# A change to a kernel

A Trainium2 kernel in raw Bass. Each change is traced through the code before it is run; then its result is given, and at the end why.

## The inputs

From the reference program:

~~~python
D_MODEL = 2048
BATCH = 1
SEQ = 256
DEPTH = 1
RET_HEADS = 8
RET_DK = 128
RET_DV = 256
RET_CHUNK = 128
ROPE_BASE = 10000.0
MOBA_HEADS = 16
MOBA_HD = 128
MOBA_BLOCK = 256
MOBA_TOPK = 3
MOBA_Q_CHUNK = 64
D_FF = 5632
CONV_WIDTH = 3
NORM_EPS = 1e-6
GN_EPS = 1e-5
RET_QK_W = RET_HEADS * RET_DK
RET_V_W = RET_HEADS * RET_DV
MOBA_W = MOBA_HEADS * MOBA_HD
IN_SPLITS = (RET_QK_W, RET_QK_W, RET_V_W, RET_V_W, MOBA_W, MOBA_W, MOBA_W, D_MODEL, D_MODEL)
IN_WIDTH = sum(IN_SPLITS)
IN_OFFSETS = [int(o) for o in np.cumsum(IN_SPLITS)[:-1]]
kernel_name = "hybrid_retention_moba_convffn_block"
_drawn_inputs = setup_inputs
def setup_inputs(seed: int = 0) -> dict:
    key = jax.random.key(seed)
    ks = jax.random.split(key, 18)
    f32 = jnp.float32
    L, D = DEPTH, D_MODEL
    def nrm(k, shape, scale):
        return jax.random.normal(k, shape, f32) * scale
    return {
        "x": nrm(ks[0], (BATCH, SEQ, D), 1.0),
        "c": nrm(ks[1], (BATCH, D), 1.0),
        "ada_w": nrm(ks[2], (L, D, 6 * D), 0.01),
        "ada_b": nrm(ks[3], (L, 6 * D), 0.01),
        "mix_norm_pre": 1.0 + nrm(ks[4], (L, D), 0.05),
        "mix_norm_post": 1.0 + nrm(ks[5], (L, D), 0.05),
        "w_in": nrm(ks[6], (L, D, IN_WIDTH), D ** -0.5),
        "ret_w_o": nrm(ks[7], (L, RET_V_W, D), RET_V_W ** -0.5),
        "moba_w_o": nrm(ks[8], (L, MOBA_W, D), MOBA_W ** -0.5),
        "w_out": nrm(ks[9], (L, D, D), D ** -0.5),
        "ffn_norm_pre": 1.0 + nrm(ks[10], (L, D), 0.05),
        "ffn_norm_post": 1.0 + nrm(ks[11], (L, D), 0.05),
        "ffn_w_up": nrm(ks[12], (L, D, 2 * D_FF), D ** -0.5),
        "ffn_conv_w": nrm(ks[13], (L, CONV_WIDTH, 2 * D_FF), CONV_WIDTH ** -0.5),
        "ffn_conv_b": nrm(ks[14], (L, 2 * D_FF), 0.01),
        "ffn_w_down": nrm(ks[15], (L, D_FF, D), D_FF ** -0.5),
    }
def setup_inputs(seed=0):
    import zlib
    import numpy as np
    out = dict(_drawn_inputs(seed))
    spreads = {}
    factors = {'ffn_conv_b': 7.379}
    for name, (base, spread) in spreads.items():
        noise = np.random.default_rng([zlib.crc32(name.encode()), seed]).standard_normal(out[name].shape)
        drawn = base * np.exp(spread * noise) if base else spread * noise
        out[name] = __import__('jax').numpy.asarray(drawn.astype(out[name].dtype))
    for name, factor in factors.items():
        out[name] = (out[name] * factor).astype(out[name].dtype)
    return out
~~~

## The kernel

This version passes the check below. Parts that the changes do not touch are left out, as marked.

~~~python
import math
from contextlib import ExitStack
import numpy as np
import concourse.bass as bass
from concourse import mybir
F32 = mybir.dt.float32
F32R = mybir.dt.float32r
ALU = mybir.AluOpType
ACT = mybir.ActivationFunctionType
AX = mybir.AxisListType
P = 128
SEQ, D = 256, 2048
T = SEQ // P
KT = D // P
RET_HEADS, RET_DK, RET_DV = 8, 128, 256
MOBA_HEADS, MOBA_HD = 16, 128
D_FF = 5632
NORM_EPS, GN_EPS = 1e-6, 1e-5
ROPE_BASE = 10000.0
NC = 512
# ... lines 21 to 44 left out
G_OUT = G_MOBAO + 4
G_UP = G_OUT + 4
X2_SCALED = ((0, 0, 4 * SEQ), (1, 0, 2 * SEQ), (1, 2 * SEQ, 4 * SEQ), (0, 4 * SEQ, 5 * SEQ), (1, 4 * SEQ, D), (0, 5 * SEQ, D))
X2_PARTS = ((0, 0, D // 2), (0, D // 2, D), (1, 0, D // 2), (1, D // 2, 3 * D // 4), (1, 3 * D // 4, D))
# ... lines 49 to 54 stand in the diff
def hybrid_block(nc, x, c, ada_w, ada_b, mix_norm_pre, mix_norm_post, w_in, ret_w_o, moba_w_o, w_out,
                 ffn_norm_pre, ffn_norm_post, ffn_w_up, ffn_conv_w, ffn_conv_b, ffn_w_down,
                 identity, rope_cos, rope_sin, causal, decay_dram, out):
# ... lines 58 to 60 left out
    def sem(name):
        return ctx.enter_context(nc.semaphore(name))
# ... lines 63 to 71 left out
    with ctx:
# ... lines 73 to 75 left out
        lhs = sb("lhs", [P, KT, 2 * SEQ], F32R)
# ... lines 77 to 103 left out
        squares = sb("squares", [P, T, 4])
        mean_sq = sb("mean_sq", [P, T])
        rstd = sb("rstd", [P, T])
# ... lines 107 to 109 left out
        x_sb, gate_b = m["x_sb"], m["gate_b"]
# ... lines 111 to 154 left out
        gain_b, y_gain, gT, g_lhs = m["gain_b"], m["y_gain"], m["gT"], m["g_lhs"]
        diag1, diag2 = m["diag1"], m["diag2"]
        h_pad, h_conv, h_low, a_act = m["h_pad"], m["h_conv"], m["h_low"], m["a_act"]
        ps = ctx.enter_context(nc.psum_tensor("ps", [P, 8, NC], F32))
# ... lines 159 to 165 left out
        high_ready = sem("high_ready")
        split_ready = sem("split_ready")
# ... lines 168 to 173 stand in the diff
        consts_in = sem("consts_in")
        ident_in = sem("ident_in")
# ... lines 176 to 180 left out
        norm_sum = sem("norm_sum")
        norm_mean = sem("norm_mean")
        root_loaded = sem("root_loaded")
        norm_root = sem("norm_root")
# ... lines 185 to 243 left out
        y_squared = sem("y_squared")
        y_gained = sem("y_gained")
# ... lines 246 to 251 stand in the diff
        x2_scaled = sem("x2_scaled")
        mod2 = sem("mod2")
# ... lines 254 to 261 left out
        y2_done = sem("y2_done")
        y2_summed = sem("y2_summed")
        y2_mean = sem("y2_mean")
        y2_root = sem("y2_root")
        y2_inv = sem("y2_inv")
# ... lines 267 to 272 stand in the diff
        vectors = ((c[0], 0, 1), (ada_b[0, 0:2 * D], 3, 5), (mix_norm_pre[0], 1, 2), (ada_b[0, 3 * D:5 * D], 5, 7),
                   (ffn_norm_pre[0], 2, 3))
# ... lines 275 to 343 left out
        def _(sp):
            def first_ada(st, slot):
# ... lines 346 to 352 left out
                rows_, width = ada_rows(st), ada_width(st)
# ... lines 354 to 359 left out
            def first_load(n, st, pair, g):
                wait(sp, split_ready, n - 7)
# ... lines 362 to 364 left out
            for n in range(3):
                load_row(sp, n).then_inc(rows_in, 16)
            for t in range(T):
                sp.dma_start(x_sb[:, t, :], x[0, t * P:(t + 1) * P, :]).then_inc(x_in[t], 16)
# ... lines 369 to 382 left out
            def load(w, G, col):
                for b in range(4):
                    sp.wait_ge(split_ready, 8 * G - 8 + 2 * b + 2)
                    sp.dma_start(stage[:, b, :, :], w_tile(w, b, col)).then_inc(loaded[b], 16)
# ... lines 387 to 391 left out
            def load_halves(G, col):
                for b in range(4):
                    sp.wait_ge(split_ready, 8 * G - 8 + 2 * b + 2)
# ... lines 395 to 406 left out
            with sp.Fori(0, UPS) as j:
                for b in range(4):
                    sp.wait_ge(split_ready, 8 * (G_UP + j) - 8 + 2 * b + 2)
                    for half in range(2):
                        sp.dma_start(stage[:, b, :, half * 2 * P:(half + 1) * 2 * P],
                                     up[:, b * KB:(b + 1) * KB, half, bass.ds(j * 2 * P, 2 * P)]).then_inc(loaded[b], 16)
            down = ffn_w_down[0].rearrange("(k p) n -> p k n", p=P)
            with sp.Fori(0, DOWNS) as kb:
                for n in range(4):
# ... lines 416 to 427 stand in the diff
            for n, src in enumerate((mix_norm_post[0], ffn_norm_post[0], ada_b[0, 2 * D:3 * D], ada_b[0, 5 * D:6 * D])):
                pool.dma_start(post_rows[n * KT:(n + 1) * KT, :],
# ... lines 430 to 434 left out
            def chunk(j):
                for q in range(8):
# ... lines 437 to 440 left out
                    pool.dma_start(ada_ring[:, q % 4, :, :],
                                   bg[:, 2 * q:2 * q + 2, bass.ds(j * ADA_BG + 2 * D, ADA_BG)]
                                   ).then_inc(ada_in[q % 4], 16)
# ... lines 444 to 449 stand in the diff
                for t in range(T):
                    acc = ps[:, bank + t, :]
                    hi = lhs[:, kt, t * P:(t + 1) * P]
                    lo = lhs[:, kt, SEQ + t * P:SEQ + (t + 1) * P]
                    pe.matmul(acc, hi, w_high[:, slot, k, :], start=kt == 0, stop=False)
                    pe.matmul(acc, hi, w_low[:, slot, k, :], start=False, stop=False)
                    last = pe.matmul(acc, lo, w_high[:, slot, k, :], start=False, stop=kt == KT - 1)
                return last
            def product(G, parity, out_before=None, lhs_phase=None, side=None):
                for h in range(HB):
                    if h == 0 and out_before is not None:
                        pe.wait_ge(*out_before)
                    if lhs_phase is not None:
                        pe.wait_ge(lhs_ready, 8 * lhs_phase + h + 1)
# ... lines 464 to 466 left out
                    last.then_inc(used, 1)
                    if side is not None:
                        side(h)
            def product_turned(G, free, side):
                for h in range(HB):
# ... lines 472 to 482 left out
                    last.then_inc(used, 1)
# ... lines 484 to 498 left out
            def turn_x():
                pe.wait_ge(x_scaled, 2)
                for pair in range(KT // 2):
                    wait(pe, xT_ready, pair - 3)
# ... lines 503 to 510 left out
            def direct_sums(st, lo, hi):
# ... lines 512 to 516 left out
                for at in range(lo, hi):
                    k, i = divmod(at, width)
                    kt = ada_rows(st) * direct_slot(st) + k
# ... lines 520 to 545 left out
            def first_streamed(n, st, j, summed):
                for t in range(T):
# ... lines 548 to 550 left out
                    for i, pair in enumerate(FIRST_PAIRS[st]):
# ... lines 552 to 554 left out
                        for k in range(2):
                            kt, slot = 2 * pair + k, (n + i) % 4
# ... lines 557 to 723 left out
            def last_out(G, parity):
                def part(h, t):
# ... lines 726 to 734 left out
                for h in range(HB - 3):
                    pe.wait_ge(split_ready, 8 * G + h + 1)
                    part(h, 0)
                    part(h, 1).then_inc(used, 1)
# ... lines 739 to 741 left out
                last.then_inc(out_first, 1)
                for h in range(HB - 3, HB):
                    part(h, 1).then_inc(used, 1)
            last_out(G_UP - 1, (G_UP - 1) % 2)
            def turn_x2(pair, tokens=(0, 1)):
                if pair > 1:
                    pe.wait_ge(u2_even, pair - 1)
                    pe.wait_ge(u2_odd, pair - 1)
                for t in tokens:
                    pe.wait_ge(x2_scaled, scaled_by(pair, t))
# ... lines 752 to 757 stand in the diff
                for _ in range(times):
                    pe.matmul(ps[:, 0, :], ones_r[:, :], diag2[:, 0:NC], start=True, stop=True)
# ... lines 760 to 765 left out
            turn_x2(1, (0,))
            keep_busy(4)
# ... lines 768 to 775 stand in the diff
                return last
            def up_lows(h, parity):
                for kt in (2 * h, 2 * h + 1):
                    for ct in range(4):
                        last = pe.matmul(ps[:, 4 * parity + ct, 0:SEQ], w_low[:, h % 4, kt % 2, ct * P:(ct + 1) * P],
                                         lhs[:, kt, 0:SEQ], start=False, stop=False)
                return last
            def up_product(j, parity, first):
                G = G_UP + j
                for h in range(HB):
                    if h == 0:
                        if first and parity == 0:
                            pe.wait_ge(y_gained, 8)
                        elif first:
                            pe.wait_ge(gain_ready, 5)
                        else:
                            pe.wait_ge(up_sum, j - 1)
# ... lines 793 to 802 stand in the diff
                        up_high(h, parity).then_inc(used, 1)
                    if first and parity == 0 and h == 6:
                        pe.wait_ge(u2_even, KT // 2)
                        pe.wait_ge(u2_odd, KT // 2)
# ... lines 807 to 815 left out
            def down_step(kb, parity, first=False, final=False):
                G = G_DOWN + kb
                for h in range(HB):
# ... lines 819 to 835 left out
                    last.then_inc(used, 1)
# ... lines 837 to 851 left out
            for n in range(4):
# ... lines 853 to 857 left out
                last.then_inc(used, 1)
            pe.wait_ge(g_split, 2 * (DOWNS - 1) + 2)
            for t in range(T):
                for n in range(4):
                    if t == 0:
                        pe.wait_ge(split_ready, 8 * (G_DOWN + DOWNS - 1) + 4 + n + 1)
                    last_part(n, t, n, 1, True).then_inc(y2_done, 1)
        @block.scalar
        def _(act):
            def high_part(n, slot, h, load_count):
                if h % 2 == 0:
                    act.wait_ge(loaded[slot], load_count)
                wait(act, used, n - 3)
                act.activation(w_high[:, h % 4, :, :], stage[:, slot, 2 * (h % 2):2 * (h % 2) + 2, :],
                               ACT.Copy).then_inc(high_ready, 1)
# ... lines 873 to 877 left out
            def lhs_pair(phase, i, src, G_before):
                wait(act, used, 8 * G_before + i + 1)
                act.activation(lhs[:, 2 * i:2 * i + 2, 0:SEQ], src[:, 2 * i:2 * i + 2, :], ACT.Copy
                               ).then_inc(lhs_high, 1)
            def load_root_table():
                act.wait_ge(ones_set, 1)
                act.activation(spare_root[:, :], ones[:, 0:1], ACT.Sqrt).then_inc(root_loaded, 1)
# ... lines 885 to 890 stand in the diff
            act.wait_ge(cols_turned, 1)
            act.activation(c_act[:, :], ps[:, 4, 0:KT], ACT.Silu).then_inc(cols_ready, 1)
            act.activation(cols[:, :], ps[:, 4, 0:7 * KT], ACT.Copy).then_inc(cols_ready, 1)
            junk = src_b[:, 0:8, :].rearrange("p k n -> p (k n)")
            load_root_table()
            for t in range(T):
# ... lines 897 to 899 left out
                act.activation(junk, x_sb[:, t, :], ACT.Square, accum_out=squares[:, t, 0:1]).then_inc(squared, 1)
            root_of_norm(0)
            act.wait_ge(norm_inv, 1)
            act.activation(x_sb[:, 0, :], x_sb[:, 0, :], ACT.Copy, scale=rstd[:, 0:1]).then_inc(x_scaled, 1)
            for i in range(KT // 2):
                act.wait_ge(x_turned, i + 1)
                act.activation(src_a[:, 2 * i:2 * i + 2, :], ps[:, i % 4, :].rearrange("p (k n) -> p k n", k=2),
                               ACT.Copy).then_inc(xT_ready, 1)
            act.wait_ge(cols_turned, 2)
            act.activation(post_cols[:, :], ps[:, 5, 352:352 + 4 * KT], ACT.Copy).then_inc(cols_ready, 1)
            act.activation(conv_cols[:, :, :], ps[:, 5, 0:352].rearrange("p (n k) -> p n k", n=4), ACT.Copy
                           ).then_inc(cols_ready, 1)
            def keep_v(n, done, bank):
                act.wait_ge(used, done)
# ... lines 914 to 917 left out
            def first_u(st):
                act.wait_ge(scale1_ready, st + 1)
                for pair in FIRST_PAIRS[st]:
                    for kt in (2 * pair, 2 * pair + 1):
                        act.activation(src_b[:, kt, :], src_a[:, kt, :], ACT.Identity, bias=shift1[:, kt:kt + 1],
                                       scale=scale1[:, kt:kt + 1]).then_inc(u_ready, 1)
                    act.wait_ge(u_ready, 2 * pair + 2)
                    lhs_pair(0, pair, src_b, -1)
            def keep_streamed(n):
                for st, j, t in kept_before(n, (0,)):
                    if t == 0:
                        act.wait_ge(n_first, j + 1)
                    else:
                        act.wait_ge(used, FIRST_END[0, j] + 1)
                    act.activation(gate_b[:, t, j * NC:(j + 1) * NC], ps[:, 6 + t, :], ACT.Copy).then_inc(n_kept, 1)
            for n in range(8 * G_FIRST):
# ... lines 934 to 939 left out
                wait(act, used, n - 3)
# ... lines 941 to 1070 left out
            def square_y(n, t, parity):
                wait(act, y_squared, 2 * n + t)
                act.activation(gT[:, 40:42, :].rearrange("p k n -> p (k n)"), ps[:, 2 * parity + t, :], ACT.Square,
                               accum_out=squares[:, t, n:n + 1]).then_inc(y_squared, 1)
            for G in range(G_RETO, G_UP):
                phase, n = divmod(G - G_RETO + 4, 4)
                def side(h):
# ... lines 1078 to 1090 left out
                    if G_MOBAO < G <= G_OUT and h == 5:
                        k = G - 1 - G_MOBAO
                        act.wait_ge(merge_turned, k + 1)
                        act.activation(src_a[:, 4 * k:4 * k + 4, :], ps[:, 4:6, :].rearrange("p b (k n) -> p (b k) n", k=2),
                                       ACT.Copy).then_inc(merge_kept, 1)
                    if G_MOBAO < G <= G_OUT and h == 1:
                        k = G - 1 - G_MOBAO
                        act.wait_ge(gain_spread, k + 1)
                        act.activation(gain_b[:, k * NC:(k + 1) * NC], ps[:, 6, :], ACT.Copy).then_inc(gain_ready, 1)
                    if G == G_OUT and h == 5:
                        act.wait_ge(gated, 8 + 12)
                        for t in range(T):
                            act.dma_start(x_sb[:, t, :], x[0, t * P:(t + 1) * P, :]).then_inc(x_back, 16)
                    if G > G_OUT and h == 3:
                        act.wait_ge(used, 8 * G)
# ... lines 1106 to 1111 left out
            def up_side(j, par_before):
                def side(h):
                    if h == 3:
                        act.wait_ge(used, 8 * (G_UP + j))
                        wait(act, up_sum, j - 1)
                        act.activation(h_low[:, :, :], ps[:, 4 * par_before:4 * par_before + 4, SEQ:2 * SEQ],
                                       ACT.Copy).then_inc(up_low, 1)
# ... lines 1119 to 1123 left out
            def square_x2(i):
                t, lo, hi = X2_PARTS[i]
                n = i if t == 0 else i - 2
                act.wait_ge(x2_ready, i + 1)
# ... lines 1128 to 1157 stand in the diff
                if h == 0:
                    act.wait_ge(gain_spread, 5)
                    act.activation(gain_b[:, :].rearrange("p (b n) -> p b n", b=4), ps[:, 4:8, :], ACT.Copy
                                   ).then_inc(gain_ready, 1)
                up_side(1, 0)(h)
            def up_loads(j):
                return G_UP - G_FIRST + 2 * j + 2
            group(G_UP, first_up_side, up_loads(0))
            group(G_UP + 1, second_up_side, up_loads(1))
# ... lines 1167 to 1169 left out
            def g_part(kb, i, parity):
                act.wait_ge(g_ready, 2 * kb + i + 1)
                wait(act, used, 8 * (G_DOWN + kb - 1))
                act.activation(g_lhs[:, parity, 2 * i:2 * i + 2, 0:SEQ], gT[:, bass.ds(KB * kb + 2 * i, 2), :], ACT.Copy
                               ).then_inc(g_high, 1)
            def down_side(kb, parity, first=False):
                def side(h):
# ... lines 1177 to 1180 left out
                    if h in (4, 5):
                        g_part(kb + 1, h - 4, 1 - parity)
# ... lines 1183 to 1188 left out
                group(G_DOWN + 2 * i + 2, down_side(2 * i + 2, 0), down_loads(2 * i + 2))
            group(G_DOWN + DOWNS - 2, down_side(DOWNS - 2, 1), down_loads(DOWNS - 2))
# ... lines 1191 to 1196 stand in the diff
                    if half == 0:
                        act.wait_ge(loaded[n], 16 * down_loads(DOWNS - 1))
                    act.wait_ge(used, i - 3)
                    act.activation(w_high[:, n, :, :], stage[:, n, 2 * half:2 * half + 2, :], ACT.Copy
                                   ).then_inc(high_ready, 1)
            for t in range(T):
                for n in range(4):
                    i = 4 * t + n
                    act.wait_ge(y2_done, i + 1)
# ... lines 1206 to 1213 stand in the diff
                dve.wait_ge(high_ready, n + 1)
                dve.tensor_tensor(w_low[:, h % 4, :, :], stage[:, slot, 2 * (h % 2):2 * (h % 2) + 2, :],
                                  w_high[:, h % 4, :, :].bitcast(F32), ALU.subtract).then_inc(split_ready, 1)
# ... lines 1217 to 1243 left out
            def lhs_pair(phase, i, src):
                dve.wait_ge(lhs_high, 8 * phase + i + 1)
                dve.tensor_tensor(lhs[:, 2 * i:2 * i + 2, SEQ:2 * SEQ], src[:, 2 * i:2 * i + 2, :],
                                  lhs[:, 2 * i:2 * i + 2, 0:SEQ].bitcast(F32), ALU.subtract).then_inc(lhs_ready, 1)
            def mean_of_norm():
                dve.tensor_scalar(rstd[:, :], squares[:, :, 0], 1.0 / D, NORM_EPS, ALU.mult, ALU.add).then_inc(norm_mean, 1)
            def inverse_root(k):
                dve.wait_ge(norm_root, k + 1)
                dve.reciprocal(rstd[:, :], rstd[:, :]).then_inc(norm_inv, 1)
# ... lines 1253 to 1312 left out
            def rotate(n, t, bank, done):
# ... lines 1314 to 1316 left out
                half = RET_DK // 2
# ... lines 1318 to 1392 left out
            def add_low(s, first, g, p):
# ... lines 1394 to 1396 left out
                dve.tensor_tensor((qT, kT)[g][:, 2 * p:2 * p + 2, :], ps[:, 2 * p:2 * p + 2, 0:SEQ], qk_low[:, p, :, :],
                                  ALU.add).then_inc(mqk_ready, 1)
            def moba_set(s, first=False, closing=False):
                def side_of(g):
                    ret = ret_side(G_MOBA) if first and g == 0 else None
                    def side(h):
# ... lines 1403 to 1410 left out
                        if (g, h) == (3, 0):
# ... lines 1412 to 1414 left out
                            scale = 1.0 / math.sqrt(MOBA_HD)
                            dve.scalar_tensor_tensor(
                                out=p0[:, :, :], in0=ps[:, 4, :].rearrange("p (h n) -> p h n", h=SETH), scalar=scale,
                                in1=mask[:, 0:P].unsqueeze(1).broadcast_to([P, SETH, P]),
                                op0=ALU.mult, op1=ALU.add).then_inc(masked, 1)
                            dve.scalar_tensor_tensor(
                                out=p1[:, :, :], in0=ps[:, 5:7, :].rearrange("p b (h n) -> p (b h) n", h=2), scalar=scale,
                                in1=mask[:, P:3 * P].unsqueeze(1).broadcast_to([P, SETH, SEQ]),
                                op0=ALU.mult, op1=ALU.add).then_inc(masked, 1)
                        if (g, h) == (3, 1):
                            dve.wait_ge(masked, 2 * s + 2)
                            dve.tensor_reduce(row_max[:, 0:SETH], p0[:, :, :], AX.X, ALU.max).then_inc(maxed, 1)
                            dve.tensor_reduce(row_max[:, SETH:2 * SETH], p1[:, :, :], AX.X, ALU.max).then_inc(maxed, 1)
                            dve.wait_ge(maxed, 2 * s + 2)
                            dve.tensor_scalar(neg_max[:, :], row_max[:, :], -1.0, None, ALU.mult).then_inc(neg_ready, 1)
                        if (g, h) == (3, 4):
# ... lines 1431 to 1436 left out
                            dve.tensor_tensor(p1[:, :, :], p1[:, :, :],
                                              inv_sum[:, SETH:2 * SETH].unsqueeze(2).broadcast_to([P, SETH, SEQ]), ALU.mult
                                              ).then_inc(probs_ready, 1)
                        if closing and g == 3 and h >= 4:
                            lhs_pair(1, h - 4, src_a)
                    return side
                for g in range(4):
                    group(G_MOBA + 4 * s + g, side_of(g), (G_MOBA + 4 * s + g - G_FIRST, (g + 1) % 2))
            moba_set(0, first=True)
# ... lines 1446 to 1453 stand in the diff
                a = (0, 3 * KT)[which]
                dve.scalar_tensor_tensor(out=gain[:, :], in0=ada_cols[:, a:a + KT], scalar=1.0,
                                         in1=post_cols[:, (2 + which) * KT:(3 + which) * KT], op0=ALU.add, op1=ALU.add
                                         ).then_inc(gain_col, 1)
                dve.wait_ge(gain_col, 4 * which + 1)
                dve.tensor_tensor(gain[:, :], gain[:, :], post_cols[:, which * KT:(which + 1) * KT], ALU.mult
# ... lines 1460 to 1466 left out
            def diagonal(diag, n, i, tile):
                for part, column in enumerate((gain_high, gain_low)):
                    at = (2 * n + part) * NC + i * P
                    dve.tensor_scalar(diag[:, at:at + P], ident[:, :], column[:, tile:tile + 1].bitcast(F32), None,
                                      ALU.mult).then_inc(gain_diag, 1)
            for G in range(G_RETO, G_UP):
                phase, n = divmod(G - G_RETO + 4, 4)
                def side(h):
                    if h == 2 and G <= G_FIRST + ADA_CHUNKS:
                        split_chunk(G - 1 - G_FIRST, G % 2)
                    if G_RETO < G <= G_MOBAO and h == 3:
                        k = G - 1 - G_RETO
                        dve.wait_ge(used, 8 * G)
                        dve.wait_ge(gate_ready, 2 * k + 2)
                        for t in range(T):
                            a = gate_a[:, t, k * NC:(k + 1) * NC]
                            dve.tensor_tensor(a, a, ps[:, 2 * ((G - 1) % 2) + t, :], ALU.mult).then_inc(gated, 1)
                    if G_MOBAO < G <= G_OUT and h == 3:
                        k = G - 1 - G_MOBAO
                        dve.wait_ge(used, 8 * G)
                        dve.wait_ge(gateb_ready, T)
                        for t in range(T):
                            b = gate_b[:, t, k * NC:(k + 1) * NC]
                            dve.tensor_tensor(b, b, ps[:, 2 * ((G - 1) % 2) + t, :], ALU.mult).then_inc(gated, 1)
                        dve.wait_ge(gated, 8 + 3 * k + 2)
                        a = gate_a[:, :, k * NC:(k + 1) * NC]
                        dve.tensor_tensor(a, a, gate_b[:, :, k * NC:(k + 1) * NC], ALU.add).then_inc(gated, 1)
# ... lines 1494 to 1501 left out
                    if G == G_MOBAO and h == 4:
                        dve.wait_ge(ada_kept, 16 * D // ADA_BG)
# ... lines 1504 to 1509 left out
                    if G == G_OUT and h == 4:
# ... lines 1511 to 1513 left out
                        dve.scalar_tensor_tensor(out=scale2[:, :], in0=ada_cols[:, 2 * KT:3 * KT], scalar=1.0,
                                                 in1=cols[:, 6 * KT:7 * KT], op0=ALU.add, op1=ALU.add).then_inc(mod2, 1)
                        dve.wait_ge(mod2, 2)
                        dve.tensor_tensor(scale2[:, :], scale2[:, :], cols[:, 2 * KT:3 * KT], ALU.mult).then_inc(mod2, 1)
# ... lines 1518 to 1535 left out
            def up_side(j, par_before):
                def side(h):
                    if h == 3:
                        dve.wait_ge(up_low, j)
                        wait(dve, conv_step, 12 * (j - 1))
                        dve.tensor_tensor(h_pad[:, :, 2:2 + SEQ], ps[:, 4 * par_before:4 * par_before + 4, 0:SEQ],
                                          h_low[:, :, :], ALU.add).then_inc(up_sum, 1)
# ... lines 1543 to 1553 left out
                            conv(acc, c, tile, h - 4, None if h == 4 else acc).then_inc(conv_step, 1)
                    if h == 7:
                        dve.wait_ge(a_ready, j)
# ... lines 1557 to 1566 stand in the diff
                dve.reciprocal(rstd[:, t:t + 1], rstd[:, t:t + 1]).then_inc(norm_inv, 1)
                dve.wait_ge(norm_inv, k + 1)
            def add_back(i):
                t, lo, hi = X2_PARTS[i]
                dve.scalar_tensor_tensor(out=x_sb[:, t, lo:hi], in0=y_gain[:, t, lo:hi], scalar=rstd[:, t:t + 1],
                                         in1=x_sb[:, t, lo:hi], op0=ALU.mult, op1=ALU.add).then_inc(x2_ready, 1)
            def scale_row(i):
                t, lo, hi = X2_SCALED[i]
                wide = SEQ
                dve.tensor_scalar(gT[:, 0:KT, :].rearrange("p (q t) n -> p q t n", t=T)[:, lo // wide:hi // wide, t, :],
                                  x_sb[:, t, lo:hi].rearrange("p (q n) -> p q n", n=wide), rstd[:, t:t + 1], None, ALU.mult
                                  ).then_inc(x2_scaled, 1)
            def modulate_odd(i):
                dve.wait_ge(x2_turned, i + 1)
                dve.tensor_scalar(gT[:, 2 * i + 1, :], ps[:, 5 + 2 * (i % 2), 0:SEQ], scale2[:, 2 * i + 1:2 * i + 2],
# ... lines 1582 to 1617 stand in the diff
                    scale_row(3 + h)
            def second_up_side(h):
                if h == 3:
                    dve.wait_ge(x2_turned, 8)
                    dve.memset(h_pad[:, :, 0:2], 0.0).then_inc(pad_set, 1)
                up_side(1, 0)(h)
            group(G_UP, first_up_side)
            group(G_UP + 1, second_up_side)
# ... lines 1626 to 1628 left out
            def g_part(kb, i, parity):
                dve.wait_ge(g_high, 2 * kb + i + 1)
                dve.tensor_tensor(g_lhs[:, parity, 2 * i:2 * i + 2, SEQ:2 * SEQ], gT[:, bass.ds(KB * kb + 2 * i, 2), :],
                                  g_lhs[:, parity, 2 * i:2 * i + 2, 0:SEQ].bitcast(F32), ALU.subtract).then_inc(g_split, 1)
# ... lines 1633 to 1647 left out
            for half in range(2):
                for n in range(4):
                    dve.wait_ge(high_ready, 8 * G_LAST + 4 * half + n + 1)
                    dve.tensor_tensor(w_low[:, n, :, :], stage[:, n, 2 * half:2 * half + 2, :],
# ... lines 1652 to 1679 stand in the diff
    names = ["x", "c", "ada_w", "ada_b", "mix_norm_pre", "mix_norm_post", "w_in", "ret_w_o", "moba_w_o", "w_out",
             "ffn_norm_pre", "ffn_norm_post", "ffn_w_up", "ffn_conv_w", "ffn_conv_b", "ffn_w_down"]
    half = RET_DK // 2
    angle = (np.arange(SEQ, dtype=np.float32)[:, None]
             * (ROPE_BASE ** (-np.arange(half, dtype=np.float32) / half)).astype(np.float32)[None, :])
# ... lines 1685 to 1708 left out
~~~

## The check

Each version is built for the chip and then run in the instruction-level simulator with its race detector on. The run must end, and the outputs must be finite and agree with the reference within bounds. A version can fail by a data race, a semaphore race, a deadlock, NaN or inf, wrong values, a read of memory that it has not written, or a refusal by the build. The simulator fills memory that was never written with NaN and refuses most reads of bytes that still belong to an earlier tile.

## Change 1, to the kernel above

~~~diff
--- before.py
+++ after.py
@@ -49,6 +49,8 @@
 UPS = D_FF // (2 * P)
 G_DOWN = G_UP + UPS
 DOWNS = D_FF // (KB * P)
+OUT_VECTOR = ((0, 0), (0, 1), (1, 0), (1, 1), (1, 2))
+OUT_POOL = ((0, 2), (0, 3), (1, 3))
 ADA_BG = 256
 ADA_CHUNKS = 4 * D // ADA_BG
 MASKED = -1.7e38
@@ -168,6 +170,8 @@
         used = sem("used")
         lhs_high = sem("lhs_high")
         lhs_ready = sem("lhs_ready")
+        u2_first_high = sem("u2_first_high")
+        u2_first_ready = sem("u2_first_ready")
         rows_in = sem("rows_in")
         post_rows_in = sem("post_rows_in")
         x_in = [sem("x_in0"), sem("x_in1")]
@@ -246,6 +250,7 @@
         x2_ready = sem("x2_ready")
         x2_squared = sem("x2_squared")
         x2_turned = sem("x2_turned")
+        x2_turned_first = sem("x2_turned_first")
         u2_even = sem("u2_even")
         u2_odd = sem("u2_odd")
         out_first = sem("out_first")
@@ -267,6 +272,8 @@
         y2_squared = sem("y2_squared")
         y2_gained = sem("y2_gained")
         out_ready = sem("out_ready")
+        out_scaled = sem("out_scaled")
+        out_pool = sem("out_pool")
         stored = sem("stored")
         ada_line = nc.dram_tensor("ada_line", (1, ADA_BG), F32, kind="Internal").ap()
         block = ctx.enter_context(nc.Block())
@@ -416,12 +423,11 @@
                     sp.wait_ge(split_ready, 8 * (G_DOWN + kb) - 8 + 2 * n + 2)
                     sp.dma_start(stage[:, n, :, :],
                                  down[:, bass.ds(kb * KB, KB), n * NC:(n + 1) * NC]).then_inc(loaded[n], 16)
-            for t in range(T):
-                for half in range(2):
-                    sp.wait_ge(out_ready, 2 * t + half + 1)
-                    sp.dma_start(out[0, t * P:(t + 1) * P, half * D // 2:(half + 1) * D // 2],
-                                 y_gain[:, t, half * D // 2:(half + 1) * D // 2]).then_inc(stored, 16)
-            sp.wait_ge(stored, 16 * 2 * T)
+            for i, (t, q) in enumerate(OUT_VECTOR):
+                sp.wait_ge(out_ready, i + 1)
+                sp.dma_start(out[0, t * P:(t + 1) * P, q * NC:(q + 1) * NC],
+                             y_gain[:, t, q * NC:(q + 1) * NC]).then_inc(stored, 16)
+            sp.wait_ge(stored, 16 * 4 * T)
         @block.gpsimd
         def _(pool):
             pool.memset(ones[:, :], 1.0).then_inc(ones_set, 1)
@@ -444,6 +450,10 @@
             chunk(0)
             with pool.Fori(1, ADA_CHUNKS) as j:
                 chunk(j)
+            for i, (t, q) in enumerate(OUT_POOL):
+                pool.wait_ge(out_scaled, i + 1)
+                o = y_gain[:, t, q * NC:(q + 1) * NC]
+                pool.tensor_tensor(o, o, x_sb[:, t, q * NC:(q + 1) * NC], ALU.add).then_inc(out_pool, 1)
         @block.tensor
         def _(pe):
             def multiply(kt, bank, slot, k):
@@ -752,6 +762,8 @@
                     for k in range(2):
                         last = pe.transpose(ps[:, 4 + 2 * (pair % 2) + k, t * P:(t + 1) * P],
                                             gT[:, 2 * pair + t, k * P:(k + 1) * P], ident[:, :])
+                        if pair == 0 and t == 1 and k == 0:
+                            last.then_inc(x2_turned_first, 1)
                 if 1 in tokens:
                     last.then_inc(x2_turned, 1)
             def keep_busy(times):
@@ -768,8 +780,12 @@
             turn_x2(0, (1,))
             turn_x2(1, (1,))
             keep_busy(4)
-            def up_high(h, parity):
+            def up_high(h, parity, first=False):
                 for kt in (2 * h, 2 * h + 1):
+                    if first and kt == 0:
+                        pe.wait_ge(u2_first_ready, 1)
+                    if first and kt == 1:
+                        pe.wait_ge(lhs_ready, 8 * 4 + 1)
                     for ct in range(4):
                         last = pe.matmul(ps[:, 4 * parity + ct, :], w_high[:, h % 4, kt % 2, ct * P:(ct + 1) * P],
                                          lhs[:, kt, :], start=kt == 0, stop=kt == KT - 1)
@@ -793,10 +809,11 @@
                     if first and parity == 0:
                         if h < 6:
                             turn_x2(h + 2)
-                        pe.wait_ge(lhs_ready, 8 * 4 + h + 1)
+                        if h:
+                            pe.wait_ge(lhs_ready, 8 * 4 + h + 1)
                     pe.wait_ge(split_ready, 8 * G + h + 1)
                     if h % 2 == 0:
-                        up_high(h, parity)
+                        up_high(h, parity, first and parity == 0 and h == 0)
                         up_lows(h, parity).then_inc(used, 1)
                     else:
                         up_lows(h, parity)
@@ -885,6 +902,9 @@
             def root_of_norm(k, which=slice(0, T)):
                 act.wait_ge(norm_mean, k + 1)
                 act.activation(rstd[:, which], rstd[:, which], ACT.Sqrt).then_inc(norm_root, 1)
+            def root_of_row(t, part):
+                return act.activation(rstd[:, t:t + 1], squares[:, t, part:part + 1], ACT.Sqrt,
+                                      bias=mean_sq[:, t:t + 1], scale=1.0 / D)
             act.dma_start(ident[:, :], identity[:, :]).then_inc(ident_in, 16)
             for n in (3, 4):
                 load_row(act, n).then_inc(rows_in, 16)
@@ -1128,30 +1148,42 @@
                 wait(act, x2_squared, i)
                 act.activation(gT[:, 16:20, :].rearrange("p k n -> p (k n)")[:, 0:hi - lo], x_sb[:, t, lo:hi], ACT.Square,
                                accum_out=squares[:, t, n:n + 1]).then_inc(x2_squared, 1)
-            def modulate_even(i):
-                act.wait_ge(x2_turned, i + 1)
+            def modulate_even(i, turned=x2_turned):
+                act.wait_ge(turned, i + 1)
                 act.activation(gT[:, 2 * i, :], ps[:, 4 + 2 * (i % 2), 0:SEQ], ACT.Identity,
                                bias=shift2[:, 2 * i:2 * i + 1], scale=scale2[:, 2 * i:2 * i + 1]).then_inc(u2_even, 1)
             def first_up_side(h):
                 if h == 0:
                     act.wait_ge(out_first, 1)
                     square_y(3, 0, 1)
-                    root_of_norm(1, slice(0, 1))
+                    act.wait_ge(norm_mean, 2)
+                    act.wait_ge(y_squared, 7)
+                    root_of_row(0, 3).then_inc(norm_root, 1)
                     square_x2(0)
                     act.wait_ge(used, 8 * G_UP)
                     square_y(3, 1, 1)
-                    root_of_norm(2, slice(1, 2))
+                    act.wait_ge(y_squared, 8)
+                    root_of_row(1, 3).then_inc(norm_root, 1)
                     square_x2(1)
+                    act.wait_ge(norm_mean, 3)
+                    act.wait_ge(x2_squared, 2)
+                    root_of_row(0, 1).then_inc(norm_root, 1)
                     square_x2(2)
-                    root_of_norm(3, slice(0, 1))
                     square_x2(3)
                     square_x2(4)
-                    root_of_norm(4, slice(1, 2))
+                    act.wait_ge(norm_mean, 4)
+                    act.wait_ge(x2_squared, 5)
+                    root_of_row(1, 2).then_inc(norm_root, 1)
                     act.wait_ge(mod2, 3)
-                    modulate_even(0)
+                    modulate_even(0, x2_turned_first)
                 act.wait_ge(u2_even, h + 1)
-                act.wait_ge(u2_odd, h + 1)
-                lhs_pair(4, h, gT, G_UP - 1)
+                if h == 0:
+                    act.activation(lhs[:, 0, 0:SEQ], gT[:, 0, :], ACT.Copy).then_inc(u2_first_high, 1)
+                    act.wait_ge(u2_odd, 1)
+                    act.activation(lhs[:, 1, 0:SEQ], gT[:, 1, :], ACT.Copy).then_inc(lhs_high, 1)
+                else:
+                    act.wait_ge(u2_odd, h + 1)
+                    lhs_pair(4, h, gT, G_UP - 1)
                 if h < HB - 1:
                     modulate_even(h + 1)
             def second_up_side(h):
@@ -1191,6 +1223,9 @@
             act.wait_ge(root_loaded, 2)
             load_root_table()
             G_LAST = G_DOWN + DOWNS - 1
+            def scale_out(t, q):
+                o = y_gain[:, t, q * NC:(q + 1) * NC]
+                act.activation(o, o, ACT.Copy, scale=rstd[:, t:t + 1]).then_inc(out_scaled, 1)
             for half in range(2):
                 for n in range(4):
                     i = 8 * G_LAST + 4 * half + n
@@ -1206,8 +1241,21 @@
                     wait(act, y2_squared, i)
                     act.activation(gT[:, 0:2, :].rearrange("p k n -> p (k n)"), ps[:, 2 * n + t, :], ACT.Square,
                                    accum_out=squares[:, t, n:n + 1]).then_inc(y2_squared, 1)
+                    if i in (4, 5):
+                        if i == 4:
+                            act.wait_ge(y2_inv, 1)
+                            act.wait_ge(y2_gained, 4)
+                        scale_out(0, i - 2)
                 act.wait_ge(y2_mean, t + 1)
-                act.activation(rstd[:, t:t + 1], rstd[:, t:t + 1], ACT.Sqrt).then_inc(y2_root, 1)
+                act.wait_ge(y2_squared, 4 * t + 4)
+                root_of_row(t, 3).then_inc(y2_root, 1)
+            act.wait_ge(y2_inv, 2)
+            act.wait_ge(y2_gained, 8)
+            scale_out(1, 3)
+            for i, (t, q) in enumerate(OUT_POOL):
+                act.wait_ge(out_pool, i + 1)
+                act.dma_start(out[0, t * P:(t + 1) * P, q * NC:(q + 1) * NC],
+                              y_gain[:, t, q * NC:(q + 1) * NC]).then_inc(stored, 16)
         @block.vector
         def _(dve):
             def low_part(n, slot, h):
@@ -1446,8 +1494,8 @@
             with dve.Fori(1, MOBA_SETS - 1) as s:
                 moba_set(s)
             moba_set(MOBA_SETS - 1, closing=True)
-            def gain_y(n, t, parity):
-                dve.wait_ge(y_squared, 2 * n + t + 1)
+            def gain_y(n, t, parity, product_done=None):
+                dve.wait_ge(*(product_done or (y_squared, 2 * n + t + 1)))
                 dve.tensor_tensor(y_gain[:, t, n * NC:(n + 1) * NC], ps[:, 2 * parity + t, :],
                                   gain_b[:, n * NC:(n + 1) * NC], ALU.mult).then_inc(y_gained, 1)
             def gain_column(which):
@@ -1557,10 +1605,10 @@
                         dve.tensor_tensor(gT[:, bass.ds(2 * (j - 1), 2), :], a_act[:, :, :], h_conv[:, 2:4, :], ALU.mult
                                           ).then_inc(g_ready, 1)
                 return side
-            def mean_of_row(k, t, parts):
-                dve.tensor_reduce(mean_sq[:, t:t + 1], squares[:, t, 0:parts], AX.X, ALU.add).then_inc(norm_sum, 1)
+            def mean_of_rows(rows_, parts, k):
+                dve.tensor_reduce(mean_sq[:, rows_], squares[:, rows_, 0:parts], AX.X, ALU.add).then_inc(norm_sum, 1)
                 dve.wait_ge(norm_sum, k)
-                dve.tensor_scalar(rstd[:, t:t + 1], mean_sq[:, t:t + 1], 1.0 / D, NORM_EPS, ALU.mult, ALU.add
+                dve.tensor_scalar(mean_sq[:, rows_], mean_sq[:, rows_], 1.0 / D, NORM_EPS, ALU.mult, ALU.add
                                   ).then_inc(norm_mean, 1)
             def inverse_of_row(k, t):
                 dve.wait_ge(norm_root, k + 1)
@@ -1582,36 +1630,43 @@
                                   shift2[:, 2 * i + 1:2 * i + 2], ALU.mult, ALU.add).then_inc(u2_odd, 1)
             def first_up_side(h):
                 if h == 0:
+                    dve.wait_ge(y_squared, 6)
+                    mean_of_rows(slice(0, T), 3, 1)
                     dve.wait_ge(gain_ready, 4)
-                    dve.wait_ge(y_squared, 7)
-                    mean_of_row(1, 0, 4)
-                    gain_y(3, 0, 1)
+                    gain_y(3, 0, 1, (out_first, 1))
                     inverse_of_row(1, 0)
                     dve.wait_ge(y_gained, 7)
                     dve.wait_ge(x_back, 32)
                     add_back(0)
                     add_back(1)
-                    dve.wait_ge(y_squared, 8)
-                    mean_of_row(2, 1, 4)
-                    gain_y(3, 1, 1)
+                    gain_y(3, 1, 1, (used, 8 * G_UP))
+                    dve.wait_ge(x2_squared, 1)
+                    dve.tensor_scalar(mean_sq[:, 0:1], squares[:, 0, 0:1], 1.0 / D, NORM_EPS, ALU.mult, ALU.add
+                                      ).then_inc(norm_mean, 1)
                     inverse_of_row(2, 1)
                     dve.wait_ge(y_gained, 8)
                     add_back(2)
-                    dve.wait_ge(x2_squared, 2)
-                    mean_of_row(3, 0, 2)
                     add_back(3)
                     add_back(4)
                     inverse_of_row(3, 0)
                     scale_row(0)
-                    dve.wait_ge(x2_squared, 5)
-                    mean_of_row(4, 1, 3)
+                    dve.wait_ge(x2_squared, 4)
+                    mean_of_rows(slice(1, T), 2, 2)
                     inverse_of_row(4, 1)
                     scale_row(1)
                     scale_row(2)
                     dve.wait_ge(mod2, 3)
                     modulate_odd(0)
                     scale_row(3)
-                lhs_pair(4, h, gT)
+                if h == 0:
+                    dve.wait_ge(u2_first_high, 1)
+                    dve.tensor_tensor(lhs[:, 0, SEQ:2 * SEQ], gT[:, 0, :], lhs[:, 0, 0:SEQ].bitcast(F32), ALU.subtract
+                                      ).then_inc(u2_first_ready, 1)
+                    dve.wait_ge(lhs_high, 8 * 4 + 1)
+                    dve.tensor_tensor(lhs[:, 1, SEQ:2 * SEQ], gT[:, 1, :], lhs[:, 1, 0:SEQ].bitcast(F32), ALU.subtract
+                                      ).then_inc(lhs_ready, 1)
+                else:
+                    lhs_pair(4, h, gT)
                 if h < HB - 1:
                     modulate_odd(h + 1)
                 if h in (1, 2):
@@ -1652,28 +1707,28 @@
                                       w_high[:, n, :, :].bitcast(F32), ALU.subtract).then_inc(split_ready, 1)
             dve.wait_ge(g_ready, UPS)
             dve.wait_ge(gain_ready, 5)
-            def y2_gain(t, n):
-                dve.wait_ge(y2_squared, 4 * t + n + 1)
+            def y2_gain(t, n, product_done=None):
+                dve.wait_ge(*(product_done or (y2_squared, 4 * t + n + 1)))
                 dve.tensor_tensor(y_gain[:, t, n * NC:(n + 1) * NC], ps[:, 2 * n + t, :],
                                   gain_b[:, n * NC:(n + 1) * NC], ALU.mult).then_inc(y2_gained, 1)
             for t in range(T):
                 for n in range(3):
                     y2_gain(t, n)
-                dve.wait_ge(y2_squared, 4 * t + 4)
-                dve.tensor_reduce(mean_sq[:, t:t + 1], squares[:, t, :], AX.X, ALU.add).then_inc(y2_summed, 1)
+                dve.wait_ge(y2_squared, 4 * t + 3)
+                dve.tensor_reduce(mean_sq[:, t:t + 1], squares[:, t, 0:3], AX.X, ALU.add).then_inc(y2_summed, 1)
                 dve.wait_ge(y2_summed, t + 1)
-                dve.tensor_scalar(rstd[:, t:t + 1], mean_sq[:, t:t + 1], 1.0 / D, NORM_EPS, ALU.mult, ALU.add
+                dve.tensor_scalar(mean_sq[:, t:t + 1], mean_sq[:, t:t + 1], 1.0 / D, NORM_EPS, ALU.mult, ALU.add
                                   ).then_inc(y2_mean, 1)
-                y2_gain(t, 3)
+                y2_gain(t, 3, (y2_done, 4 * t + 4))
                 dve.wait_ge(y2_root, t + 1)
                 dve.reciprocal(rstd[:, t:t + 1], rstd[:, t:t + 1]).then_inc(y2_inv, 1)
                 dve.wait_ge(y2_inv, t + 1)
                 dve.wait_ge(y2_gained, 4 * t + 4)
-                for half in range(2):
-                    o = y_gain[:, t, half * D // 2:(half + 1) * D // 2]
-                    dve.scalar_tensor_tensor(out=o, in0=o, scalar=rstd[:, t:t + 1],
-                                             in1=x_sb[:, t, half * D // 2:(half + 1) * D // 2],
-                                             op0=ALU.mult, op1=ALU.add).then_inc(out_ready, 1)
+                for t_, q in OUT_VECTOR:
+                    if t_ == t:
+                        o = y_gain[:, t, q * NC:(q + 1) * NC]
+                        dve.scalar_tensor_tensor(out=o, in0=o, scalar=rstd[:, t:t + 1], in1=x_sb[:, t, q * NC:(q + 1) * NC],
+                                                 op0=ALU.mult, op1=ALU.add).then_inc(out_ready, 1)
 def kernel(**inputs):
     import concourse.bacc as bacc
     from concourse.bass_utils import run_bass_kernel_spmd
~~~

### Trace

1. The diff in order.
 - Constants: `OUT_VECTOR` has 5 pieces and `OUT_POOL` 3, together 8 quarters.
 - New semaphores: `u2_first_high`, `u2_first_ready`, `x2_turned_first`, `out_scaled`, `out_pool`.
 - SP: five quarter stores of `y_gain`; the final wait becomes 16*4*T = 128.
 - Pool: three in-place adds of `x_sb` into `y_gain`.
 - PE: an increment inside `turn_x2` (bank 4), and waits per `kt` in the first `up_high`.
 - ACT: `root_of_row` (reads `squares` and `mean_sq`, writes `rstd`), new order in `first_up_side`, split first `lhs` pair, `scale_out`, three stores.
 - DVE: `gain_y` and `y2_gain` may wait on the product alone; `mean_of_rows` writes `mean_sq`; split first `lhs` low part; quarter outputs.

2. Store counts. Do 8 stores happen? SP issues (0,0),(0,1),(1,0),(1,1),(1,2); ACT issues (0,2),(0,3),(1,3). That is 8*16 = 128, the waited total, and only the full total is waited on. `out_ready` rises once per `OUT_VECTOR` entry in the same order. The counts agree.

3. `norm_mean` and `norm_root` counts. `root_of_norm(0)` leaves `norm_mean` 1 and `norm_root` 1. `mean_of_rows(slice(0, T), 3, 1)` gives 2, the row 0 `tensor_scalar` gives 3, `mean_of_rows(slice(1, T), 2, 2)` gives 4. ACT waits for 2, 3 and 4. ACT's four roots give `norm_root` 2, 3, 4, 5, matching `inverse_of_row(k)` waiting for k+1. `norm_sum` reaches 1 and 2 as waited.

4. Does that exchange hang? DVE: `gain_y(3,0)`, `norm_root` 2, `add_back(0)`, `add_back(1)`, `gain_y(3,1)`, `x2_squared` 1, mean, `norm_root` 3. ACT: `square_y(3,0)`, root, `square_x2(0)` needing `x2_ready` 1, `used` 8*G_UP, `square_y(3,1)`, root giving `norm_root` 3, `square_x2(1)`, `norm_mean` 3, root giving 4, then `square_x2(2..4)` on `x2_ready` 3..5. DVE does `add_back(2..4)` between `norm_root` 3 and 4, waits for `x2_squared` 4, then gives `norm_mean` 4. Every wait has an earlier source, so no cycle.

5. Small tiles. `mean_of_rows` reads `squares[:, :, 0:3]` while `square_y(3,0)` may write `squares[:, 0, 3:4]`: disjoint columns. `square_x2(0)` overwrites `squares[:,0,0]` only after ACT's `norm_mean` 2, so the reduce is over. `rstd[:,0]` is rewritten by `root_of_row(0, 1)` after `square_x2(1)` saw `x2_ready` 2, hence after both its readers. `rstd[:,1]` is rewritten after `x2_squared` 5, which needs `x2_ready` 5. The row 0 write to `mean_sq` follows `norm_root` 2, after its ACT reader. All ordered.

6. `x2_turned_first`. Pair 0 puts k=0 in bank 4 and k=1 in bank 5. The increment is on the t=1, k=0 transpose, the last write to bank 4 for that pair; the t=0 one was earlier and PE matmuls complete in program order. PE then writes bank 5, banks 6 and 7, and bank 0 in `keep_busy`. ACT reads bank 4 alone, and pair 2 waits for `u2_even` 1. This closes.

7. First `lhs` pair. ACT writes `lhs[:,0]` high with no `used` wait beside it, but it already passed `act.wait_ge(used, 8 * G_UP)`. DVE waits `u2_first_high` for the low half; PE waits `u2_first_ready` for kt=0 and `lhs_ready` 33 for kt=1. `lhs_high` and `lhs_ready` each still rise once for the pair. No gap here.

8. `gain_y` with `product_done`. Question: what now orders it against ACT's square of the same bank? `gain_y(3, 0, 1, (out_first, 1))` reads `ps[:, 2, :]` on DVE. ACT runs `act.wait_ge(out_first, 1)` then `square_y(3, 0, 1)`, which reads `ps[:, 2 * parity + t, :]`, also bank 2, all 128 partitions. Before the change DVE waited `y_squared` 7, the square's own increment. Now DVE holds only `y_squared` 6, `norm_mean`'s own sums, `gain_ready` 4 and `out_first` 1. ACT's `square_y` waits `y_squared` 6, not `y_gained`. Neither engine waits for the other, and both start on the same increment.

9. Is a pair of reads harmless? The bytes are only read, so this is no ordinary read-write race. The Trainium skill's PSUM page, however, counts ScalarE read with VectorE read on one bank and quadrant as a collision, with wrong data returned; the hardware neither arbitrates nor stalls. Different banks would be safe, but here both engines stream the whole of bank 2. The suspicion stands.

10. The same in the other places. `gain_y(3, 1, 1, (used, 8 * G_UP))` reads bank 3; ACT waits `used` 8*G_UP and then squares bank 3. `y2_gain(0, 3, (y2_done, 4))` reads bank 6, and ACT at i=3 waits `y2_done` 4 and squares bank 6. `y2_gain(1, 3, (y2_done, 8))` meets the i=7 square on bank 7. Four unordered pairs in all.

11. Does a later PE write depend on the lost order? `up_product` waits `y_gained` 8, which no longer implies that `square_y(3, 1, 1)` is over, and it writes banks 0 to 3. Its first `up_high` waits `u2_first_ready`, which follows `u2_first_high`, issued after ACT waited `y_squared` 8. That write is ordered. `keep_busy` writes only bank 0.

12. The tail. `scale_out(0, 2)` at i=4 waits `y2_inv` 1 and `y2_gained` 4. DVE reaches those from `y2_squared` 3, `y2_done` 4 and `y2_root` 1, all given during t=0. `scale_out(1, 3)` waits 2 and 8. Pool waits `out_scaled` i+1 and touches quarters that DVE's outputs do not; its operands are SBUF only, legal for GpSimd. ACT stores after `out_pool` i+1. The `root_of_row` bias and scale forms are ones that ACTIVATE takes.

13. Weighing. Counts, small tiles, `lhs` and the tail close. What remains is ACT and DVE reading one PSUM bank with nothing between them, met first on bank 2 at `gain_y(3, 0, 1, (out_first, 1))` and certain to be unordered on every schedule. Residual doubt is whether the check's detector counts two reads of a bank as a conflict. Forecast: a PSUM bank conflict, reported as a data race.

Verdict before the run: it fails with a data race (chance of passing: 36 in 100).

### Result

The version failed with a data race.

~~~text
PsumBankConflict: PSUM bank conflict (core 0): Activation READ(ps) and the earlier DVE READ(ps) both use PSUM bank 2, partitions 0-31, and nothing orders them: the earlier instruction is DVE instruction #1273 and engine Activation is only synchronized with DVE instructions through #1269.
Prior Instruction I-11731 : DVE TensorTensor wait:S[out_first]>=1 out=[dt.float32@y_gain_set+1536:[[4096, 128], [1, 512]]] in=[dt.float32@ps_set+1024:[[4096, 128], [1, 512]], dt.float32@gain_b_set+1536:[[2048, 128], [1, 512]]] op=AluOpType.mult  update:S[y_gained]++1
Current Instruction I-8429 : ACT Activation wait:S[y_squared]>=6 out=[dt.float32@gT_set+10240:[[11264, 128], [1, 512]], dt.float32@squares_set+3:[[8, 128], [1, 1]]] in=[dt.float32@ps_set+1024:[[4096, 128], [1, 512]], 0, 1, 0] func=ActivationFunctionType.Square  update:S[y_squared]++1
~~~

## Trying a fix

Step 8 found this: I-11731 is `gain_y(3, 0, 1, (out_first, 1))` on DVE, I-8429 ACT's `square_y(3, 0, 1)`; both read bank 2 (`ps_set+1024`), and `y_squared` 6 orders neither. The extra argument is also at fault in step 10's three other pairs; the default squared waits order all four.

~~~diff
--- before.py
+++ after.py
@@ -1634,5 +1634,5 @@
                     mean_of_rows(slice(0, T), 3, 1)
                     dve.wait_ge(gain_ready, 4)
-                    gain_y(3, 0, 1, (out_first, 1))
+                    gain_y(3, 0, 1)
                     inverse_of_row(1, 0)
                     dve.wait_ge(y_gained, 7)
@@ -1640,5 +1640,5 @@
                     add_back(0)
                     add_back(1)
-                    gain_y(3, 1, 1, (used, 8 * G_UP))
+                    gain_y(3, 1, 1)
                     dve.wait_ge(x2_squared, 1)
                     dve.tensor_scalar(mean_sq[:, 0:1], squares[:, 0, 0:1], 1.0 / D, NORM_EPS, ALU.mult, ALU.add
@@ -1720,5 +1720,5 @@
                 dve.tensor_scalar(mean_sq[:, t:t + 1], mean_sq[:, t:t + 1], 1.0 / D, NORM_EPS, ALU.mult, ALU.add
                                   ).then_inc(y2_mean, 1)
-                y2_gain(t, 3, (y2_done, 4 * t + 4))
+                y2_gain(t, 3)
                 dve.wait_ge(y2_root, t + 1)
                 dve.reciprocal(rstd[:, t:t + 1], rstd[:, t:t + 1]).then_inc(y2_inv, 1)
~~~

The four gains now wait for `y_squared` 7 and 8 and `y2_squared` 4 and 8, so each starts after the square of its bank. ACT reaches square 8 after `x2_ready` 1, given before that gain, and the tail squares need only earlier gains, so no cycle appears. No count changes. The shortened sums and the early root operands stay. The remaining risk is a later fault in the split `lhs` pair or the shared stores that the stop at bank 2 hid. Chance of passing: 86 in 100.

The patched version passed the check.

The run confirms that the three edited calls suffice for the check; the patched version was not run on a chip. The patch cures the fault: each of the four gains now waits for the square of its bank. It gives up their freedom to start on the product alone and keeps the rest of the change. The `product_done` parameters stay, now unused. No edit was tested alone, so banks 3, 6 and 7 rest on the code.

## Why change 1 failed

The deciding rule is that two engines may not use one PSUM bank and quadrant unordered, reads included. The Trainium skill's PSUM page states it, and the check applies it. Before the change, `dve.wait_ge(y_squared, 2 * n + t + 1)` and `dve.wait_ge(y2_squared, 4 * t + n + 1)` protected these reads: each waits for the square's own increment, so the square completes before DVE reads.

A chip is exposed too: that page measured ScalarE and VectorE reads of one bank and quadrant raising `PSUM_COLLISION`, with wrong data mostly returned. Whether the two reads overlap in time in this kernel is not run.

The trace in hindsight. The forecast before the first run was right, by the right cause. Step 8 decided it, by comparing what the two engines wait for, and step 9 supplied the rule for two reads.

Step 10's count of four unordered pairs, on banks 2, 3, 6 and 7, recounts correctly; the patched version has none of them, since all four waits return to the square's semaphore. The failing run named one pair only, and the other three were not run separately.

The result settles the doubt in step 13: the detector does count two reads of a bank. Steps 3 and 6 rest partly on left-out lines: the earlier call that leaves `norm_mean` at 1, and the t=0 transpose of pair 0.

To carry over. When a change moves a PSUM reader's wait from another engine's read of that bank to the matmul that fills it, check that the two readers are still ordered: unordered ScalarE and VectorE reads of one bank and quadrant conflict even though neither writes.
